# A change to a kernel

A Trainium2 kernel in raw Bass. Each change is traced through the code before it is run; then its result is given, and at the end why.

## The inputs

From the reference program:

~~~python
D_MODEL = 1024
BATCH = 1
SEQ = 256
DEPTH = 1
SB_HEADS = 8
SB_HEAD_DIM = 64
SB_WIDTH = SB_HEADS * SB_HEAD_DIM
SB_BLOCK = 128
POOL_WINDOWS = (2, 4, 8, 16)
POOL_GROUPS = 4
POOL_GROUP_DIM = 64
POOL_WIDTH = POOL_GROUPS * POOL_GROUP_DIM
GM_GROUPS = 4
GM_GROUP_DIM = 64
GM_WIDTH = GM_GROUPS * GM_GROUP_DIM
GM_CHUNK = 128
N_BRANCH = 3
D_FF = 4 * D_MODEL
RMS_EPS = 1e-6
IN_SIZES = (SB_WIDTH, SB_WIDTH, SB_WIDTH, POOL_WIDTH, GM_WIDTH, GM_WIDTH, N_BRANCH * D_MODEL)
D_IN = sum(IN_SIZES)
IN_SPLITS = tuple(int(s) for s in np.cumsum(IN_SIZES)[:-1])
DEPTH_2 = 2
N_MIXERS = 2
N_CONV_LAYERS = (DEPTH_2 + 1) // 2
N_ATTN_LAYERS = DEPTH_2 // 2
N_HEADS = 16
HEAD_DIM = D_MODEL // N_HEADS
MOBA_BLOCK = 256
MOBA_TOP_K = 3
Q_CHUNK = 64
CONV_WIDTH = 31
D_FF_2 = 4 * D_MODEL
N_MOD = 6
EPS = 1e-6
_drawn_inputs = setup_inputs
def setup_inputs(seed=0):
    out = dict(first_inputs(seed))
    for name, value in second_inputs(seed + 1).items():
        if name != "x":
            out[name + "_2"] = value
    return out
def setup_inputs(seed=0):
    import zlib
    import numpy as np
    out = dict(_drawn_inputs(seed))
    spreads = {}
    factors = {'gm_gain': 4.664,
     'b_spatial': 3.01,
     'mix_norm_g_2': 3.805,
     'conv_b_in_2': 8.0,
     'conv_dw_b_2': 8.0,
     'conv_ln_g_2': 4.692,
     'conv_ln_b_2': 8.0,
     'conv_b_out_2': 8.0,
     'attn_q_norm_g_2': 8.0,
     'attn_k_norm_g_2': 8.0}
    for name, (base, spread) in spreads.items():
        noise = np.random.default_rng([zlib.crc32(name.encode()), seed]).standard_normal(out[name].shape)
        drawn = base * np.exp(spread * noise) if base else spread * noise
        out[name] = __import__('jax').numpy.asarray(drawn.astype(out[name].dtype))
    for name, factor in factors.items():
        out[name] = (out[name] * factor).astype(out[name].dtype)
    return out
~~~

## The kernel

This version passes the check below. Parts that the changes do not touch are left out, as marked.

~~~python
from contextlib import ExitStack
import numpy as np
import concourse.bass as bass
from concourse import mybir
ALU = mybir.AluOpType
ACT = mybir.ActivationFunctionType
AX = mybir.AxisListType
F32 = mybir.dt.float32
F32R = mybir.dt.float32r
I32 = mybir.dt.int32
P = 128
SEQ = 256
TT = SEQ // P
D = 1024
KT = D // P
UNIT = 2048
RING = 4
# ... lines 18 to 21 left out
HD = 64
# ... lines 23 to 35 left out
U_QKV, U_WO = 105, 117
N_UNITS = 153
C_ID, C_ONE, C_TRI, C_M01, C_KEEP, C_NEG, C_DIST, C_SEL, C_END = 0, 128, 256, 384, 512, 640, 768, 1152, 1184
PARAMS = {}
# ... lines 40 to 46 left out
TAP_GROUPS = 8
CH = 32
STRIPS = P // CH
# ... lines 50 to 53 left out
REP_COLS = 4 * (TAP_GROUPS - 1) + SEQ
# ... lines 55 to 73 left out
def build_kernel(nc, x, w_in, w_pool, pool_scale, gm_gain, w_spatial, b_spatial, w_br_sb, w_br_pool,
# ... lines 75 to 80 left out
    with ctx:
# ... lines 82 to 84 left out
        def place(name, shape, dt=F32):
            at = size[0]
            size[0] += (nbytes(shape) + 31) // 32 * 32
            return nc.alloc_sbuf_tensor_at(name, shape, dt, offset=at)
        def area(name, n):
            start = size[0]
            size[0] += n
            def at(tile, offset, shape, dt=F32):
# ... lines 93 to 95 left out
        raw = place("raw", [P, RING, UNIT])
        hi = place("hi", [P, RING, UNIT], F32R)
        lo = place("lo", [P, RING, UNIT], F32R)
        X = place("X", [P, TT, D])
        hTh = place("hTh", [P, KT, SEQ], F32R)
        hTl = place("hTl", [P, KT, SEQ], F32R)
        hid_area = area("hid", 16384)
        cst = place("cst", [P, C_END])
        pcol = place("pcol", [P, N_PCOL])
        modT = place("modT", [P, 96])
        cond = place("cond", [P, 16])
# ... lines 107 to 109 left out
        ada_area = area("ada", 16384)
        row_area = area("rows", 12288)
        acc_area = area("acc", 2048)
# ... lines 113 to 116 left out
        ada_raw = ada_area("ada_raw", 0, [P, 2, 4, 512])
        ada_acc = acc_area("ada_acc", 0, [P, 512])
# ... lines 119 to 128 left out
        whole = big("whole", 24576, [P, KT, SEQ])
# ... lines 130 to 143 left out
        pp = row_area("pp", 2048, [P, 2, 16 + SEQ])
        pa = row_area("pa", 4224, [P, 2, 16 + SEQ])
        pb = row_area("pb", 6400, [P, 2, 16 + SEQ])
        gu = row_area("gu", 8576, [P, 2, SEQ])
        bsp = row_area("bsp", 10624, [P, 2, P])
        inv = big("inv", 22528, [P, 2, SEQ])
        u_pad = big("u_pad", 0, [P, 2, 2, U_COLS])
        taps4 = big("taps4", 4608, [P, 3, 2, STRIPS, REP_COLS])
        cmean = big("cmean", 32064, [P, SEQ])
        cacc = hid_area("cacc", 0, [P, KT, SEQ])
        cxc = hid_area("cxc", 8192, [P, KT, SEQ])
# ... lines 155 to 163 stand in the diff
        aS = hid_area("aS", 0, [P, 4, 2, 384])
        aT = big("aT", 24576, [P, 2, 2, 384])
        qT2 = ada_area("qT2", 0, [P, KT, SEQ])
        kT2 = ada_area("kT2", 8192, [P, KT, SEQ])
        ps = ctx.enter_context(nc.psum_tensor("ps", [P, 8, 512], F32))
# ... lines 169 to 175 left out
        sel = cst[:, C_SEL:C_SEL + CH]
        def par(name, j=0, n=1):
            at = PARAMS[name][0] + j
            return pcol[:, at:at + n]
        def sem(name):
            return ctx.enter_context(nc.semaphore(name))
        raw_landed = [sem(f"raw_landed{i}") for i in range(RING)]
        hi_made = sem("hi_made")
# ... lines 184 to 189 stand in the diff
        x_in = sem("x_in")
        cst_in = sem("cst_in")
# ... lines 192 to 222 left out
        row_kept = sem("row_kept")
# ... lines 224 to 255 left out
        sel_made = sem("sel_made")
        conv_pe = sem("conv_pe")
# ... lines 258 to 285 left out
        def split_hi(act, n, slot):
            act.wait_ge(raw_landed[slot], n_landed(n, slot))
            nc.scalar.activation(hi[:, slot], raw[:, slot], ACT.Copy).then_inc(hi_made, 1)
        def n_landed(n, slot):
            return (n - slot) * (16 // RING) + 16
        def split_lo(dve, n, slot, turn=False):
            dve.wait_ge(hi_made, n + 1)
# ... lines 293 to 304 stand in the diff
            if not isinstance(u, int) or u + RING < N_UNITS:
                split_hi(act, u + RING, slot_of(u, j))
        def dve_step(dve, u, j=None, turn=False):
            if not isinstance(u, int) or u + RING < N_UNITS:
                split_lo(dve, u + RING, slot_of(u, j), turn)
        def slot_of(u, j):
            return (u if j is None else j) % RING
        def load(sp, n, src, j=None):
            slot = slot_of(n, j)
            if not isinstance(n, int) or n >= RING:
                sp.wait_ge(lo_made, n - (RING - 1))
            dst = raw[:, slot].rearrange("p (k n) -> p k n", k=src.shape[1])
            sp.dma_start(dst, src).then_inc(raw_landed[slot], 16)
        def rows3(w):
            return w.rearrange("(k p) n -> p k n", p=P)
        def unit_w(pe, u, j, act_h, act_l, k0, bank, first, nk=4, half=None):
            slot = slot_of(u, j)
            pe.wait_ge(lo_made, u + 1)
# ... lines 323 to 337 left out
        def unit_x(pe, u, j, act_h, act_l, k0, outs, first, nk=4, cols=512, final=False, need=None):
            slot = slot_of(u, j)
            pe.wait_ge(lo_made, u + 1)
# ... lines 341 to 357 left out
        def transposes(pe, src, ready, diag=None):
# ... lines 359 to 371 left out
        def hT_act(act, fill, b, scale, bias, mod=None):
            if mod is None:
                for k in range(KT):
                    act.wait_ge(tr_done, 4 * fill + k // 2 + 1)
# ... lines 376 to 378 left out
            for f in (0, 2):
                act.wait_ge(tr_done, 4 * fill + f + 1)
# ... lines 381 to 389 left out
        def hT_dve(dve, fill, b, scale, bias, mod=None):
            if mod is None:
                for k in range(KT):
                    if k % 2 == 0:
                        dve.wait_ge(hT_hi, 8 * b + k + 2)
                    if scale is None:
                        nc.vector.tensor_tensor(hTl[:, k], tr_bank(k), hTh[:, k].bitcast(F32),
                                                ALU.subtract).then_inc(hT_lo, 1)
                    else:
                        nc.vector.scalar_tensor_tensor(out=hTl[:, k], in0=tr_bank(k), scalar=scale(k),
                                                       in1=hTh[:, k].bitcast(F32), op0=ALU.mult,
                                                       op1=ALU.subtract).then_inc(hT_lo, 1)
                return
            for f in (1, 3):
                dve.wait_ge(tr_done, 4 * fill + f + 1)
                for k in (2 * f, 2 * f + 1):
                    nc.vector.tensor_scalar(whole[:, k], tr_bank(k), scale(k), bias(k), ALU.mult,
                                            ALU.add).then_inc(whole_dve, 1)
                for k in range(2 * f - 2, 2 * f + 2):
# ... lines 409 to 411 left out
                    nc.vector.tensor_tensor(hTl[:, k], whole[:, k], hTh[:, k].bitcast(F32),
                                            ALU.subtract).then_inc(hT_lo, 1)
        links = {"dve": 0, "act": 0, "pool": 0}
        def link(dve, ins):
            links["dve"] += 1
            ins.then_inc(dve_chain, 1)
            dve.wait_ge(dve_chain, links["dve"])
        def link_act(act, ins):
            links["act"] += 1
            ins.then_inc(act_chain, 1)
            act.wait_ge(act_chain, links["act"])
        def link_pool(pool, ins):
            links["pool"] += 1
            ins.then_inc(pool_chain, 1)
# ... lines 426 to 447 left out
        def ss_col(post, c, tt=0, n=1):
            at = 4 * post + 2 * c + tt
            return stat[:, at:at + n]
        def rstd_col(post, tt=0, n=1):
            at = 8 + 2 * post + tt
            return stat[:, at:at + n]
        def rstd(dve, post, tt=0, n=1):
            at = 2 * post + tt
            rsqrt(dve, rstd_col(post, tt, n), ss_col(post, 0, tt, n), stat[:, 24 + at:24 + at + n],
                  stat[:, 16 + at:16 + at + n], D, ss_col(post, 1, tt, n))
        def mean_col(post, tt, n):
            at = 16 + 2 * post + tt
# ... lines 460 to 465 left out
        def rstd_fast(dve, root, post, tt, n):
            y, v, at = rstd_col(post, tt, n), mean_col(post, tt, n), 24 + 2 * post + tt
            a = stat[:, at:at + n]
            nc.vector.scalar_tensor_tensor(out=v, in0=ss_col(post, 0, tt, n), scalar=EPS,
                                           in1=ss_col(post, 1, tt, n), op0=ALU.add,
                                           op1=ALU.add).then_inc(mean_ok, 1)
# ... lines 472 to 479 left out
        def norm_act(act, norm, fill, b, free, scale, bias, mod=None, before=None):
# ... lines 481 to 507 left out
        def diagonals_dve(dve):
            i2, y2 = ident.unsqueeze(1).broadcast_to([P, TT, P]), rstd_col(0, 0, TT).unsqueeze(2)
            nc.vector.tensor_tensor(diag_n[:], i2, y2.broadcast_to([P, TT, P]), ALU.mult).then_inc(diag_ok, 1)
# ... lines 511 to 526 left out
        def stay_warm(n, bank=7):
            for _ in range(n):
                nc.tensor.matmul(ps[:, bank, 0:P], ones, ident, start=True, stop=True)
        def norm_pe(pe, norm):
            if norm == 4:
                pe.wait_ge(row_kept, 2)
# ... lines 533 to 556 left out
        def post_dve(dve, which, last, row):
            for q, (tt, c) in enumerate(QUARTERS):
# ... lines 559 to 562 left out
                if c:
# ... lines 564 to 567 left out
                    nc.vector.scalar_tensor_tensor(out=X[:, tt], in0=(y_tmp, sqr)[tt][:],
                                                   scalar=rstd_col(1, tt), in1=X[:, tt], op0=ALU.mult,
                                                   op1=ALU.add).then_inc(x_ver, 1)
        def gated_dve(dve, which, last, row, norm=True):
            for tt, c in QUARTERS:
# ... lines 573 to 575 left out
                ins = nc.vector.tensor_tensor(x, x, y, ALU.add)
                if c == 0:
                    ins.then_inc(x_half, 1)
                    dve.wait_ge(x_half, 2 * (which - 2) + tt + 1)
                    continue
                ins.then_inc(x_ver, 1)
# ... lines 582 to 588 stand in the diff
                                        modT[:, m:m + 1].broadcast_to([P, P]), ident,
                                        start=True, stop=True)
            last.then_inc(row_bc, 1)
        def keep_row(act, layer, i):
            act.wait_ge(row_bc, 2 * layer + i + 1)
            nc.scalar.activation((row_a, row_b)[i][:], pair(6).rearrange("p b n -> p (b n)"),
                                 ACT.Copy).then_inc(row_kept, 1)
        def hid(t, c):
            return t[:, 4 * (c % 2):4 * (c % 2) + 4]
        def mlp_pe(pe, m):
# ... lines 599 to 607 left out
            def first(c, u, j, chunk):
                pe.wait_ge(relu_done, chunk)
                unit_w(pe, u, j, hTh, hTl, 0, 4, True)
                unit_w(pe, u + 1, j + 1, hTh, hTl, 4, 4, False)
            def second(par_, u, j, chunk, after=(None, None), final=False):
                pe.wait_ge(hid_lo, chunk)
# ... lines 614 to 633 left out
        def mlp_act(act, m):
# ... lines 635 to 638 left out
            def hi_of(par_, chunk):
                act.wait_ge(sq_done, chunk + 1)
# ... lines 641 to 660 left out
        def mlp_pool(pool, m):
            def square(chunk, free):
                pool.wait_ge(relu_done, chunk + 1)
                if free:
                    pool.wait_ge(hid_lo, chunk)
                nc.gpsimd.tensor_tensor(sqr[:], relu[:], relu[:], ALU.mult).then_inc(sq_done, 1)
            square(8 * m, m > 0)
# ... lines 668 to 712 stand in the diff
                dve.wait_ge(hid_hi, chunk + 1)
                nc.vector.tensor_tensor(hid(hidl, par_).rearrange("p k n -> p (k n)"), sqr[:],
                                        hid(hidh, par_).rearrange("p k n -> p (k n)").bitcast(F32),
                                        ALU.subtract).then_inc(hid_lo, 1)
            dve_step(dve, u0)
            dve_step(dve, u0 + 1)
            ada_keep(dve, ADA_HEAD[m])
            lo_of(0, 8 * m)
# ... lines 721 to 727 stand in the diff
                    if ada is not None and j in (3, 7):
                        ada_keep(dve, ada[j // 7])
            with nc.vector.Fori(0, 3, 1) as i:
                body(8 * i + (u0 + 2), u0 + 2, range(8), 2 * i + (8 * m + 1),
# ... lines 732 to 738 stand in the diff
                if j == 2:
                    ada_keep(dve, ADA_TAIL[m])
        def mlp_sp(sp, m, w1, w2, ada_free):
            u0 = U_MLP[m]
            v1, v2 = rows3(w1), rows3(w2)
            def first(n, j, c, h):
                load(sp, n, v1[:, 4 * h:4 * h + 4, bass.ds(c * 512, 512)], j)
            def second(n, j, c, h):
                load(sp, n, v2[:, bass.ds(c * 4, 4), h * 512:h * 512 + 512], j)
            for h in range(2):
                first(u0 + h, u0 + h, 0, h)
            for h in range(2):
                first(u0 + 2 + h, u0 + 2 + h, 1, h)
            sp.wait_ge(*ada_free)
            for h in range(2):
                ada_load(sp, ADA_HEAD[m], h)
            for h in range(2):
                second(u0 + 4 + h, u0 + 4 + h, 0, h)
            with nc.sync.Fori(0, 3, 1) as i:
                n, s = 8 * i + (u0 + 6), u0 + 6
                for j in range(8):
                    c = 2 * i + (2, 1, 3, 2)[j // 2]
                    (first, second)[j // 2 % 2](n + j, s + j, c, j % 2)
                    if m < 2 and j % 2 == 0:
                        ada_load(sp, ada_loop(m, i)[j // 4], j // 2 % 2)
            for h in range(2):
                second(u0 + 30 + h, u0 + 30 + h, 7, h)
                ada_load(sp, ADA_TAIL[m], h)
        ada_bT = par("ada_b", 0, 96)
# ... lines 768 to 771 left out
        def s_col(pair_, j, n):
            at = 320 + 16 * (pair_ % 2) + j
# ... lines 774 to 784 left out
        CHUNKS = 4
# ... lines 786 to 788 left out
        def conv_lo(dve, k):
            dve.wait_ge(cs_y, k + 1)
            dve.wait_ge(hT_hi, 32 + k + 1)
            nc.vector.tensor_tensor(hTl[:, k], cxc[:, k], hTh[:, k].bitcast(F32),
                                    ALU.subtract).then_inc(hT_lo, 1)
# ... lines 794 to 801 left out
        def _(sp):
# ... lines 803 to 847 left out
            for q in range(TAP_GROUPS):
                n = min(4, TAPS - 4 * q)
                r = CH * (q % 4)
                sp.dma_start(dwrow[r:r + CH, q // 4, 0:CH * n].rearrange("g (s c) -> g s c", c=CH),
                             conv_dw_2[0, 4 * q:4 * q + n].rearrange("s (g c) -> g s c", c=CH)).then_inc(dw_in, 16)
            mlp_sp(sp, 0, w_ff_in[0], w_ff_out[0], (o_lo, 8))
            def cin(c, h):
                load(sp, U_CIN + 2 * c + h,
                     rows3(conv_w_in_2[0])[:, :, D * h + SEQ * c:D * h + SEQ * c + SEQ])
            def cout(c, h):
                load(sp, U_COUT + 2 * h + c, rows3(conv_w_out_2[0])[:, 4 * h:4 * h + 4, 512 * c:512 * c + 512])
# ... lines 859 to 865 stand in the diff
                                     u_pad[CH * j:CH * j + CH, c % 2, :, t:t + REP_COLS]).then_inc(
                                         taps_landed[c % 3], 16)
# ... lines 868 to 873 left out
            spread(1)
            for c in range(2):
# ... lines 876 to 888 stand in the diff
                sp.wait_ge(x_ver, 2 * 5 + tt + 1)
                sp.dma_start(out[0, tt * P:(tt + 1) * P, :], X[:, tt]).then_inc(out_sem, 16)
            sp.wait_ge(out_sem, 32)
        @block.tensor
        def _(pe):
# ... lines 894 to 942 left out
            def values(h):
# ... lines 944 to 947 left out
                r, at = slice(HD * (h % 2), HD * (h % 2) + HD), (h // 2 % 2) * SEQ
                v = slice(h * HD, h * HD + HD)
                mm(pe, ps[r, 7, at:at + SEQ], vS[:, 0, v], a[:, 0:SEQ], True)
                mm(pe, ps[r, 7, at + P:at + SEQ], vS[:, 1, v], a[:, SEQ:384]).then_inc(av_done, 1)
            for s in range(12):
                g = s // 2
                bank = chunk_bank(g)
# ... lines 955 to 969 left out
                if s == 9:
# ... lines 971 to 977 left out
                    for g4 in range(4):
                        r = slice(HD * (g4 % 2), HD * (g4 % 2) + HD)
                        for tt in range(TT):
                            at = (g4 // 2) * SEQ + tt * P
# ... lines 982 to 994 left out
            def square(first, b, whole=False, between=lambda: None):
                for c in range(2):
                    if c:
                        between()
                    for h in range(2):
                        if c == 0:
                            pe.wait_ge(hT_lo, 8 * b + (8 if whole else 4 * h + 4))
                        unit_x(pe, first + 2 * c + h, None, hTh, hTl, 4 * h,
                               lambda tt, _, c=c: y_bank(tt, c), h == 0, final=c == 1 and h == 1)
            def square_by_rows(first, b):
                for h in range(2):
                    for c in range(2):
                        unit_x(pe, first + 2 * h + c, None, hTh, hTl, 4 * h,
                               lambda tt, _, c=c: y_bank(tt, c), h == 0, final=c == 1 and h == 1,
                               need=8 * b if c == 0 else None)
            def conv_taps():
                pe.wait_ge(dw_in, 16 * TAP_GROUPS)
# ... lines 1012 to 1018 left out
            def conv_in(c):
                if c >= 2:
                    pe.wait_ge(u_ok, 2 * (c - 1))
                for h in range(2):
# ... lines 1023 to 1037 stand in the diff
                    mm(pe, ps[:, 4, 0:SEQ], ones, cacc[:, k], k == 0)
                for k in (2 * c, 2 * c + 1):
                    pe.wait_ge(cs_sq, k + 1)
                    last = mm(pe, ps[:, 4, SEQ:2 * SEQ], ones, cxc[:, k])
                return last
            norm_pe(pe, 2)
            pe.wait_ge(hT_lo, 28)
            conv_in(0)
# ... lines 1046 to 1051 stand in the diff
            for k in range(2):
                last = mm(pe, ps[:, 4, 0:SEQ], ones, cacc[:, k], k == 0)
# ... lines 1054 to 1064 stand in the diff
            square_by_rows(U_COUT, 4)
            norm_pe(pe, 3)
            mlp_pe(pe, 1)
            norm_pe(pe, 4)
            def qkv(c, between=lambda: None):
                if c >= 2:
                    pe.wait_ge(qk_kept, c - 1)
                for h in range(2):
                    if c == 0:
                        pe.wait_ge(hT_lo, 48 + 4 * h + 4)
                    unit_x(pe, U_QKV + 2 * c + h, None, hTh, hTl, 4 * h,
                           lambda tt, _: ps[:, chunk_bank(c) + tt], h == 0)
                    if h == 0:
                        between()
            def qk_transposes(src, first):
                pe.wait_ge(qk_n, 1 + first // 4)
                for f in range(4):
                    if first + f >= 2:
                        pe.wait_ge(qk_T, first + f - 1)
                    for k in (2 * f, 2 * f + 1):
                        for tt in range(TT):
                            at = (k % 2) * SEQ + tt * P
                            last = nc.tensor.transpose(ps[:, 6 + f % 2, at:at + P],
# ... lines 1088 to 1103 stand in the diff
                if s < PAIRS:
                    if s == 0:
# ... lines 1106 to 1108 left out
                    for i in range(2):
                        b, r = 4 + 2 * (s % 2) + i, slice(HD * i, HD * i + HD)
# ... lines 1111 to 1142 left out
        def _(act):
            for name, src in PAR_SRC:
                at, n = PARAMS[name]
                if at < P:
                    v = src.rearrange("a (k p) -> (a k) p", p=P)
                    act.dma_start(prow[at:at + n, 0], v).then_inc(par_in[0], 16)
# ... lines 1149 to 1155 left out
            nc.scalar.activation(cond[:, 8:16], par("c", 0, 8), ACT.Sigmoid).then_inc(cond_sig, 1)
# ... lines 1157 to 1162 left out
            act.wait_ge(ada_step, 8 + 8 * 2)
# ... lines 1164 to 1187 left out
            def o_split(k, bank, cols):
                nc.scalar.activation(hidh[:, k], ps[:, bank, cols], ACT.Copy).then_inc(o_hi, 1)
# ... lines 1190 to 1234 left out
            for c in range(4):
# ... lines 1236 to 1241 left out
                                         ACT.Sigmoid, bias=par("conv_b_in", 8 + 2 * c + i)).then_inc(glu_sig, 1)
                act_step(act, U_CIN + 2 * c + 1)
# ... lines 1244 to 1250 stand in the diff
            nc.scalar.preload_act_table_set(LN_EXP)
            act.wait_ge(first_sum, 1)
            nc.scalar.activation(cmean[:], ps[:, 4, 0:SEQ], ACT.Copy, scale=1.0 / SEQ).then_inc(first_mean, 1)
            for k in range(KT):
# ... lines 1255 to 1259 left out
            nc.scalar.activation(cshift[:], ps[:, 4, 0:SEQ], ACT.Copy, scale=1.0 / D).then_inc(shift_ok, 1)
            act.wait_ge(var_ok, 2)
            link_act(act, nc.scalar.activation(crstd[:], cvar[:], ACT.Ln))
            nc.scalar.activation(crstd[:], crstd[:], ACT.Exp, scale=-0.5).then_inc(ln_guess, 1)
# ... lines 1264 to 1325 left out
        def _(dve):
            nc.vector.sem_inc(ada_step, 8)
            nc.vector.sem_inc(ada_kept, 1)
# ... lines 1329 to 1397 left out
            for s in range(12):
                dve_step(dve, U_GATE + s)
                if 1 <= s < SB_HEADS + 1:
# ... lines 1401 to 1403 left out
                    nc.vector.tensor_tensor(t3, t3, ps[:, 6, 0:384], ALU.add).then_inc(arg_done, 1)
# ... lines 1405 to 1408 left out
                if s % 2 and s >= 3 and s < SB_HEADS + 2:
                    k = (s - 3) // 2
                    dve.wait_ge(o_hi, k + 1)
                    nc.vector.tensor_tensor(hidl[:, k], ps[:, 7, (k % 2) * SEQ:(k % 2 + 1) * SEQ],
                                            hidh[:, k].bitcast(F32), ALU.subtract).then_inc(o_lo, 1)
# ... lines 1414 to 1422 left out
            for k in range(2):
                dve.wait_ge(o_hi, 4 + k + 1)
                nc.vector.tensor_tensor(hidl[:, 6 + k], gt[:, 0, k * SEQ:(k + 1) * SEQ],
                                        hidh[:, 6 + k].bitcast(F32), ALU.subtract).then_inc(o_lo, 1)
            for k in range(2):
                dve.wait_ge(o_hi, 8)
                nc.vector.scalar_tensor_tensor(out=hidl[:, 4 + k], in0=ps[:, 5, k * SEQ:(k + 1) * SEQ],
                                               scalar=par("pool_scale", k), in1=hidh[:, 4 + k].bitcast(F32),
                                               op0=ALU.mult, op1=ALU.subtract).then_inc(o_lo, 1)
# ... lines 1432 to 1443 left out
            for c in range(2):
# ... lines 1445 to 1447 left out
                nc.vector.tensor_tensor(gate[:, c], gate[:, c], g, ALU.add).then_inc(merged, 1)
# ... lines 1449 to 1454 left out
            at, n = PARAMS["conv_dw"]
            link(dve, nc.vector.tensor_copy(pcol[:, at:at + n], ps[:, 6, 0:n]))
            no_tap = CH * (TAPS % 4)
            nc.vector.memset(pcol[no_tap:P, at + n - N_CH:at + n], 0.0).then_inc(dw_ok, 1)
# ... lines 1459 to 1462 left out
            late_steps(dve, U_OUT + 3, ADA_HEAD[0])
            mlp_dve(dve, 0)
            dve.wait_ge(row_b_in, 16)
            def mod_scales(layer, vec):
                sc = (layer * 6 + vec + 1) * 8
                g = par("mix_g" if vec == 0 else "mlp_g", 8 * layer, 8)
                link(dve, nc.vector.scalar_tensor_tensor(out=modT[:, sc:sc + 8], in0=modT[:, sc:sc + 8],
                                                         scalar=1.0, in1=g, op0=ALU.add, op1=ALU.mult))
                dve_inc(mod_ok)
# ... lines 1472 to 1478 stand in the diff
            mod_hT(3, 3, 0, 0, U_MLP[0] + 31)
            dve.wait_ge(tr_done, 16)
            link(dve, nc.vector.memset(u_pad[:, :, :, 0:PAD], 0.0))
            link(dve, nc.vector.memset(u_pad[:, :, :, PAD + SEQ:], 0.0))
            def glu(c):
                if c >= 2:
                    dve.wait_ge(*taps_in(c - 2))
                for i in range(2):
                    dve.wait_ge(glu_sig, 2 * c + i + 1)
                    nc.vector.scalar_tensor_tensor(
                        out=u_pad[:, c % 2, i, PAD:PAD + SEQ],
                        in0=ps[:, chunk_bank(c), i * SEQ:(i + 1) * SEQ],
                        scalar=par("conv_b_in", 2 * c + i), in1=csg[:, c % 2, i], op0=ALU.add,
                        op1=ALU.mult).then_inc(u_ok, 1)
            for c in range(CHUNKS):
# ... lines 1494 to 1509 stand in the diff
            dve.wait_ge(var_ok, 1)
            dve.wait_ge(shift_ok, 1)
            nc.vector.tensor_tensor(cvar[:], cvar[:], ctmp[:], ALU.subtract).then_inc(var_ok, 1)
            dve.wait_ge(shift_ok, 2)
            for k in range(2):
                nc.vector.tensor_tensor(cacc[:, k], cacc[:, k], cshift[:], ALU.subtract).then_inc(cs_xc, 1)
            dve.wait_ge(var_ok, 2)
            dve.wait_ge(ln_guess, 1)
            link(dve, nc.vector.tensor_tensor(ctmp[:], crstd[:], crstd[:], ALU.mult))
# ... lines 1519 to 1522 left out
            for k in range(KT + 2):
                if k < KT:
                    if k + 2 < KT:
                        nc.vector.tensor_tensor(cacc[:, k + 2], cacc[:, k + 2], cshift[:],
                                                ALU.subtract).then_inc(cs_xc, 1)
                    dve.wait_ge(cs_xc, KT + k + 1)
# ... lines 1529 to 1533 left out
            for u in range(U_COUT, U_COUT + 2):
                dve_step(dve, u, turn=u == U_COUT)
            dve.wait_ge(pool_x, 1)
            dve.wait_ge(row_kept, 1)
            mod_scales(0, 3)
            gated_dve(dve, 2, U_COUT + 3, row_a)
            mod_hT(4, 5, 0, 3, U_COUT + 3, ADA_HEAD[1])
            mlp_dve(dve, 1)
            mod_scales(1, 0)
            dve.wait_ge(row_kept, 2)
# ... lines 1544 to 1555 stand in the diff
                                            qsq[:].rearrange("p t (h d) -> p t h d", d=HD), AX.X,
                                            ALU.add).then_inc(qk_ss, 1)
                if c in (1, 3):
                    dve.wait_ge(qk_ss, c + 1)
                    dve.wait_ge(qk_kept, c + 1)
                    at = 32 * (c // 2)
                    cut = [slice(base + at, base + at + 32) for base in (128, 64, 256, 192)]
                    rsqrt(dve, *(stat[:, q] for q in cut), HD)
                    src = (Qs, Ks)[c // 2]
# ... lines 1565 to 1571 left out
            for s in range(PAIRS + 5):
                if s < PAIRS:
                    if s >= 4:
                        dve.wait_ge(s_tr, s - 3)
                    for i in range(2):
                        dve.wait_ge(s_z, 2 * s + i + 1)
                        slope = float(np.float32(2.0 ** (-8.0 * (2 * s + i + 1) / AT_HEADS))) / SCALE
                        nc.vector.scalar_tensor_tensor(out=aS[:, s % 4, i], in0=dist, scalar=slope,
                                                       in1=ps[:, 4 + 2 * (s % 2) + i, 0:384],
                                                       op0=ALU.mult, op1=ALU.add).then_inc(s_arg, 1)
                    dve.wait_ge(s_arg, 2 * s + 2)
                    for j, c in enumerate(query_tiles):
                        ins = nc.vector.tensor_reduce(s_col(s, 2 * j, 2), aS[:, s % 4, :, c], AX.X, ALU.max)
# ... lines 1585 to 1593 left out
                if s >= 5:
                    k = s - 5
                    dve.wait_ge(hT_hi, 56 + k + 1)
                    nc.vector.tensor_tensor(hTl[:, k], ps[:, k % 2, 0:SEQ], hTh[:, k].bitcast(F32),
                                            ALU.subtract).then_inc(hT_lo, 1)
# ... lines 1599 to 1601 left out
            dve.wait_ge(row_kept, 3)
# ... lines 1603 to 1605 left out
            dve.wait_ge(row_kept, 4)
            gated_dve(dve, 5, U_MLP[2] + 31, row_b, norm=False)
        @block.gpsimd
        def _(pool):
# ... lines 1610 to 1615 left out
            pool.wait_ge(ada_kept, 2 + 1)
            src = pp
            for g, w in enumerate(WINDOWS):
                dst, at = (pa, pb)[g % 2], w - 1
# ... lines 1620 to 1624 left out
                src = dst
            nc.gpsimd.tensor_tensor(pp[:, :, 16:], pool_mean[:], pp[:, :, 16:],
                                    ALU.subtract).then_inc(pool_in, 1)
            for c in range(2):
                pool.wait_ge(product_ok, c + 1)
                nc.gpsimd.tensor_tensor(gate[:, c], gate[:, c], gate[:, 2 + c], ALU.add).then_inc(two_merged, 1)
            pool.wait_ge(o_lo, 8)
            pool.dma_start(row_a[:], row(g_mix_post[0])).then_inc(row_a_in, 16)
            pool.dma_start(row_b[:], row(g_ff_post[0])).then_inc(row_b_in, 16)
# ... lines 1634 to 1648 stand in the diff
            link_pool(pool, nc.gpsimd.tensor_tensor(row_c[:], row_c[:], row_a[:], ALU.mult))
            for tt in range(TT):
# ... lines 1651 to 1658 stand in the diff
                    a = aS[:, k % 4, :, c]
                    y = s_col(k, 12 + 2 * j, 2).unsqueeze(2).broadcast_to([P, 2, c.stop - c.start])
                    nc.gpsimd.tensor_tensor(a, a, y, ALU.mult).then_inc(s_p, 1)
            mlp_pool(pool, 2)
_INS = ["x", "w_in", "w_pool", "pool_scale", "gm_gain", "w_spatial", "b_spatial", "w_br_sb", "w_br_pool",
        "w_br_gm", "w_out", "g_mix_pre", "g_mix_post", "g_ff_pre", "g_ff_post", "w_ff_in", "w_ff_out",
        "c_2", "ada_w_2", "ada_b_2", "mix_norm_g_2", "mlp_norm_g_2", "conv_w_in_2", "conv_b_in_2",
        "conv_dw_2", "conv_dw_b_2", "conv_ln_g_2", "conv_ln_b_2", "conv_w_out_2", "conv_b_out_2",
        "attn_w_qkv_2", "attn_q_norm_g_2", "attn_k_norm_g_2", "attn_w_o_2", "mlp_w1_2", "mlp_w2_2"]
# ... lines 1668 to 1683 left out
~~~

## The check

Each version is built for the chip and then run in the instruction-level simulator with its race detector on. The run must end, and the outputs must be finite and agree with the reference within bounds. A version can fail by a data race, a semaphore race, a deadlock, NaN or inf, wrong values, a read of memory that it has not written, or a refusal by the build. The simulator fills memory that was never written with NaN and refuses most reads of bytes that still belong to an earlier tile.

## Change 1, to the kernel above

~~~diff
--- before.py
+++ after.py
@@ -155,9 +155,10 @@
         cvar = hid_area("cvar", 14336, [P, SEQ])
         ctmp = hid_area("ctmp", 15360, [P, SEQ])
         csg = row_area("csg", 4096, [P, 2, 2, SEQ])
-        cshift = acc_area("cshift", 0, [P, SEQ])
-        crstd = acc_area("crstd", 1024, [P, SEQ])
-        dw_sel = ada_area("dw_sel", 0, [P, 2, TAP_GROUPS, 2 * STRIPS, CH])
+        cshift = row_area("cshift", 4096, [P, SEQ])
+        crstd = row_area("crstd", 5120, [P, SEQ])
+        dw_sel = ada_area("dw_sel", 8192, [P, 2, TAP_GROUPS, STRIPS, CH])
+        mid_acc = [hid_area("mid_acc0", 8192, [P, 512]), ada_acc, row_area("mid_acc2", 6144, [P, 512])]
         Qs = big("Qs", 0, [P, TT, D])
         Ks = big("Ks", 8192, [P, TT, D])
         Vs = big("Vs", 16384, [P, TT, D])
@@ -184,6 +185,7 @@
         lo_made = sem("lo_made")
         used = sem("used")
         ada_landed = [sem(f"ada_landed{i}") for i in range(2)]
+        mid_landed = sem("mid_landed")
         ada_step = sem("ada_step")
         ada_cols = sem("ada_cols")
         ada_kept = sem("ada_kept")
@@ -293,12 +295,6 @@
             if turn:
                 dve.wait_ge(lo_made, n)
             nc.vector.tensor_tensor(lo[:, slot], raw[:, slot], hi[:, slot].bitcast(F32),
-                                    ALU.subtract).then_inc(lo_made, 1)
-        def pool_step(pool, u):
-            n, slot = u + RING, u % RING
-            pool.wait_ge(hi_made, n + 1)
-            pool.wait_ge(lo_made, n)
-            nc.gpsimd.tensor_tensor(lo[:, slot], raw[:, slot], hi[:, slot].bitcast(F32),
                                     ALU.subtract).then_inc(lo_made, 1)
         def act_step(act, u, j=None):
             act.wait_ge(used, u + 1)
@@ -582,7 +578,7 @@
             if norm:
                 norm_dve(dve, which + 1)
         def gate_row(pe, layer, i):
-            pe.wait_ge(ada_kept, (10, 18, 18, 24)[2 * layer + i] + 1)
+            pe.wait_ge(ada_kept, (10, 21, 22, 24)[2 * layer + i] + 1)
             for k in range(KT):
                 m = layer * 48 + (2, 5)[i] * 8 + k
                 last = nc.tensor.matmul(ps[:, 6 + k // 4, (k % 4) * P:(k % 4 + 1) * P],
@@ -668,45 +664,62 @@
             with nc.gpsimd.Fori(1, 8, 1) as c:
                 square(c + 8 * m, True)
         ADA_IN = [(0, 0, 6), (1, 0, 7)]
-        ADA_QKV = [(18 + q, 1, 6 + q) for q in range(4)]
-        ADA_HEAD = ((2, 0, 8), (10, 0, 10), (22, 1, 10))
-        ADA_TAIL = ((9, 0, 9), (17, 0, 11), (23, 1, 11))
+        ADA_MID = [(10 + q, 1, 6 + q) for q in range(3)]
+        ADA_QKV = (21, 1, 9)
+        ADA_HEAD = ((2, 0, 8), (13, 0, 10), (22, 1, 10))
+        ADA_TAIL = ((9, 0, 9), (20, 0, 11), (23, 1, 11))
+        MID_FIRST, MID_PAST = ADA_MID[0][0], ADA_MID[0][0] + len(ADA_MID)
+        STEPS_BEFORE_MID = 8 + 8 * MID_FIRST
         def ada_loop(m, i):
-            return [(2 * i + (8 * m + 3 + q), m, 2 * i + q) for q in range(2)]
+            return [(2 * i + (11 * m + 3 + q), m, 2 * i + q) for q in range(2)]
+        def skip(m):
+            return len(ADA_MID) if m else 0
+        def mid_load(pool, q, h):
+            at = 2 * q + h
+            _, layer, c = ADA_MID[q]
+            pool.wait_ge(ada_step, STEPS_BEFORE_MID + 4 * at - (0 if at else 4))
+            src = rows3(ada_w_2[layer])[:, 4 * h:4 * h + 4, c * 512:c * 512 + 512]
+            pool.dma_start(ada_raw[:, 0], src).then_inc(mid_landed, 16)
         def ada_load(sp, chunk, h):
             number, layer, c = chunk
             sp.wait_ge(ada_step, number * 8 + (4 * h + 4))
             src = rows3(ada_w_2[layer])[:, 4 * h:4 * h + 4, bass.ds(c * 512, 512)]
             sp.dma_start(ada_raw[:, h], src).then_inc(ada_landed[h], 16)
-        def ada_sum(pe, number):
+        def ada_sum(pe, number, acc=None, bank=6):
+            acc = ada_acc if acc is None else acc
             pe.wait_ge(ada_step, number * 8 + 16)
             pe.wait_ge(ada_kept, number + 1)
             for q in range(4):
-                last = nc.tensor.matmul(ps[:, 6, q:q + 1], ada_acc[:, q * P:(q + 1) * P],
+                last = nc.tensor.matmul(ps[:, bank, q:q + 1], acc[:, q * P:(q + 1) * P],
                                         ones[:, 0:1], start=True, stop=True)
             last.then_inc(ada_cols, 1)
-        def ada_unit(dve, number, h):
-            dve.wait_ge(ada_landed[h], number * 16 + 16)
+        def ada_unit(dve, number, h, skipped=0):
+            dve.wait_ge(ada_landed[h], (number - skipped) * 16 + 16)
+            ada_half(dve, number, h, ada_raw[:, h], ada_acc)
+        def mid_unit(dve, q, h):
+            dve.wait_ge(mid_landed, 16 * (2 * q + h + 1))
+            ada_half(dve, ADA_MID[q][0], h, ada_raw[:, 0], mid_acc[q])
+        def ada_half(dve, number, h, rows, acc):
             for k in range(4):
                 step = number * 8 + (8 + 4 * h + k)
-                w, s = ada_raw[:, h, k], cond[:, 4 * h + k:4 * h + k + 1]
+                w, s = rows[:, k], cond[:, 4 * h + k:4 * h + k + 1]
                 if h == 0 and k == 0:
-                    ins = nc.vector.tensor_scalar(ada_acc[:], w, s, None, ALU.mult)
+                    ins = nc.vector.tensor_scalar(acc[:], w, s, None, ALU.mult)
                 else:
                     dve.wait_ge(ada_step, step)
-                    ins = nc.vector.scalar_tensor_tensor(out=ada_acc[:], in0=w, scalar=s, in1=ada_acc[:],
+                    ins = nc.vector.scalar_tensor_tensor(out=acc[:], in0=w, scalar=s, in1=acc[:],
                                                          op0=ALU.mult, op1=ALU.add)
                 ins.then_inc(ada_step, 1)
-        def late_steps(dve, last, chunk):
+        def late_steps(dve, last, chunk, skipped=0):
             for h in range(2):
                 if chunk is not None:
-                    ada_unit(dve, chunk[0], h)
+                    ada_unit(dve, chunk[0], h, skipped)
                 dve_step(dve, last - 1 + h)
-        def ada_keep(dve, chunk):
+        def ada_keep(dve, chunk, bank=6):
             number, layer, c = chunk
             dve.wait_ge(ada_cols, number + 1)
             at = bass.ds(c * 4 + 48 * layer, 4)
-            nc.vector.tensor_tensor(modT[:, at], ps[:, 6, 0:4], ada_bT[:, at], ALU.add).then_inc(ada_kept, 1)
+            nc.vector.tensor_tensor(modT[:, at], ps[:, bank, 0:4], ada_bT[:, at], ALU.add).then_inc(ada_kept, 1)
         def mlp_dve(dve, m):
             u0 = U_MLP[m]
             def lo_of(par_, chunk):
@@ -721,7 +734,7 @@
             def body(u, s, js, chunk, ada):
                 for j in js:
                     if ada is not None and j % 2 == 0:
-                        ada_unit(dve, ada[j // 4][0], j // 2 % 2)
+                        ada_unit(dve, ada[j // 4][0], j // 2 % 2, skip(m))
                     dve_step(dve, u + j, j=s + j)
                     if j % 4 == 1:
                         lo_of(1 - j // 4, chunk + j // 4)
@@ -732,7 +745,7 @@
                      ada_loop(m, i) if m < 2 else None)
             for j in range(4 if m < 2 else 3):
                 if j < 2:
-                    ada_unit(dve, ADA_TAIL[m][0], j)
+                    ada_unit(dve, ADA_TAIL[m][0], j, skip(m))
                 dve_step(dve, u0 + 26 + j)
                 if j == 1:
                     lo_of(1, 8 * m + 7)
@@ -859,7 +872,7 @@
             def spread(c):
                 sp.wait_ge(u_ok, 2 * c + 2)
                 if c == 3:
-                    sp.wait_ge(conv_pe, 1)
+                    sp.wait_ge(conv_pe, 2)
                 for j in range(STRIPS):
                     for t in range(4):
                         sp.dma_start(taps4[CH * t:CH * t + CH, c % 3, :, j, :],
@@ -876,13 +889,13 @@
                 cout(c, 1)
             spread(2)
             spread(3)
-            mlp_sp(sp, 1, mlp_w1_2[0], mlp_w2_2[0], (conv_pe, CHUNKS))
+            mlp_sp(sp, 1, mlp_w1_2[0], mlp_w2_2[0], (conv_pe, KT))
             for c in range(6):
                 for h in range(2):
                     load(sp, U_QKV + 2 * c + h,
                          rows3(attn_w_qkv_2[0])[:, 4 * h:4 * h + 4, 512 * c:512 * c + 512])
-                    if 2 <= c:
-                        ada_load(sp, ADA_QKV[c - 2], h)
+                    if c == 0:
+                        ada_load(sp, ADA_QKV, h)
             square(U_WO, attn_w_o_2[0])
             mlp_sp(sp, 2, mlp_w1_2[1], mlp_w2_2[1], (s_z, AT_HEADS))
             for tt in range(TT):
@@ -1023,15 +1036,14 @@
                     unit_w(pe, U_CIN + 2 * c + h, None, hTh, hTl, 0, chunk_bank(c) + h, True, nk=8,
                            half=(hT_lo, 32) if c == h == 0 else None)
             def conv(c):
-                pe.wait_ge(sel_made, c + 1)
                 pe.wait_ge(*taps_in(c))
                 for kk in range(2):
+                    pe.wait_ge(sel_made, 2 * c + kk + 1)
                     for q in range(TAP_GROUPS):
                         for j in range(STRIPS):
                             last = mm(pe, ps[CH * j:CH * j + CH, 4 + c, kk * SEQ:(kk + 1) * SEQ],
-                                      dw_sel[:, c % 2, q, STRIPS * kk + j],
-                                      taps4[:, c % 3, kk, j, 4 * q:4 * q + SEQ], q == 0)
-                last.then_inc(conv_pe, 1)
+                                      dw_sel[:, kk, q, j], taps4[:, c % 3, kk, j, 4 * q:4 * q + SEQ], q == 0)
+                    last.then_inc(conv_pe, 1)
             def moments(c):
                 for k in (2 * c, 2 * c + 1):
                     pe.wait_ge(cs_xc, k + 1)
@@ -1046,6 +1058,8 @@
             gate_row(pe, 0, 0)
             conv_in(1)
             conv_in(2)
+            pe.wait_ge(row_kept, 1)
+            ada_sum(pe, ADA_MID[0][0], mid_acc[0], 7)
             conv(0)
             conv_in(3)
             pe.wait_ge(conv_kept, 2)
@@ -1054,11 +1068,13 @@
             last.then_inc(first_sum, 1)
             conv(1)
             pe.wait_ge(first_mean, 1)
+            ada_sum(pe, ADA_MID[1][0], mid_acc[1], 7)
             moments(0)
-            pe.wait_ge(row_kept, 1)
             conv(2)
             moments(1)
+            pe.wait_ge(ada_kept, MID_FIRST + 2 + 1)
             conv(3)
+            ada_sum(pe, ADA_MID[2][0], mid_acc[2], 0)
             moments(2)
             moments(3).then_inc(cs_sum, 1)
             stay_warm(18)
@@ -1088,16 +1104,15 @@
                                                        src[:, tt, k * P:(k + 1) * P], ident)
                     last.then_inc(qk_tr, 1)
             def first_unit_done():
-                ada_sum(pe, ADA_QKV[0][0])
-                pe.wait_ge(ada_kept, 18 + 2)
+                ada_sum(pe, ADA_QKV[0])
+                pe.wait_ge(ada_kept, ADA_QKV[0] + 2)
                 gate_row(pe, 1, 0)
             qkv(0)
             qkv(1, first_unit_done)
             pe.wait_ge(row_kept, 3)
-            qkv(2, lambda: ada_sum(pe, ADA_QKV[1][0]))
-            qkv(3, lambda: ada_sum(pe, ADA_QKV[2][0]))
-            qkv(4, lambda: ada_sum(pe, ADA_QKV[3][0]))
-            pe.wait_ge(ada_kept, 22 + 1)
+            qkv(2)
+            qkv(3)
+            qkv(4)
             qk_transposes(Qs, 0)
             qkv(5, lambda: qk_transposes(Ks, 4))
             for s in range(PAIRS + 4):
@@ -1244,7 +1259,7 @@
                 if c == 0:
                     keep_row(act, 0, 0)
                 if c == 2:
-                    act.wait_ge(conv_pe, 1)
+                    act.wait_ge(conv_pe, 2)
                     for k in range(2):
                         nc.scalar.activation(cacc[:, k], ps[:, 4, k * SEQ:(k + 1) * SEQ], ACT.Identity,
                                              bias=par("conv_dw_b", k)).then_inc(conv_kept, 1)
@@ -1472,7 +1487,7 @@
             def mod_hT(fill, b, layer, vec, last, chunk=None):
                 hT_dve(dve, fill, b, lambda k: mod_scale(layer, vec, k),
                        lambda k: mod_shift(layer, vec, k), mod=fill - 3)
-                late_steps(dve, last, chunk)
+                late_steps(dve, last, chunk, skip(fill - 3))
             mod_scales(0, 0)
             post_dve(dve, 1, U_MLP[0] + 31, row_b)
             norm_dve(dve, 2)
@@ -1494,16 +1509,24 @@
                 dve_step(dve, U_CIN + 2 * c)
                 glu(c)
                 dve_step(dve, U_CIN + 2 * c + 1)
+                mid_unit(dve, c // 2, c % 2)
+                if c == 2:
+                    ada_keep(dve, ADA_MID[0], 7)
             dve.wait_ge(first_mean, 1)
             for k in range(KT):
                 if k < 2:
                     nc.vector.tensor_tensor(cacc[:, k], cacc[:, k], cmean[:], ALU.subtract).then_inc(cs_xc, 1)
                 else:
-                    dve.wait_ge(conv_pe, k // 2 + 1)
+                    dve.wait_ge(conv_pe, 2 * (k // 2) + 2)
                     nc.vector.scalar_tensor_tensor(
                         out=cacc[:, k], in0=ps[:, 4 + k // 2, (k % 2) * SEQ:(k % 2 + 1) * SEQ],
                         scalar=par("conv_dw_b", k), in1=cmean[:], op0=ALU.add,
                         op1=ALU.subtract).then_inc(cs_xc, 1)
+                if k == 1:
+                    ada_keep(dve, ADA_MID[1], 7)
+                if k in (1, 3):
+                    mid_unit(dve, 2, k // 2)
+            ada_keep(dve, ADA_MID[2], 0)
             dve.wait_ge(cs_sum, 1)
             nc.vector.tensor_scalar(cvar[:], ps[:, 4, SEQ:2 * SEQ], 1.0 / D, EPS, ALU.mult,
                                     ALU.add).then_inc(var_ok, 1)
@@ -1544,12 +1567,12 @@
             gated_dve(dve, 3, U_MLP[1] + 31, row_b)
             mod_hT(5, 6, 1, 0, U_MLP[1] + 31)
             for c in range(6):
-                if 1 <= c < 5:
-                    ada_keep(dve, ADA_QKV[c - 1])
-                dve_step(dve, U_QKV + 2 * c, turn=c > 0)
-                if c < 4:
-                    for h in range(2):
-                        ada_unit(dve, ADA_QKV[c][0], h)
+                if c == 1:
+                    ada_keep(dve, ADA_QKV)
+                for h in range(2):
+                    dve_step(dve, U_QKV + 2 * c + h)
+                    if c == 0:
+                        ada_unit(dve, ADA_QKV[0], h, skip(1))
                 if c < 4:
                     dve.wait_ge(qk_sq, c + 1)
                     nc.vector.tensor_reduce(stat[:, 64 + 16 * c:80 + 16 * c].rearrange("p (t h) -> p t h", t=TT),
@@ -1634,15 +1657,28 @@
             pool.dma_start(row_c[:], row(conv_b_out_2[0])).then_inc(row_c_in, 16)
             mlp_pool(pool, 0)
             pool.wait_ge(dw_ok, 1)
-            pool.wait_ge(ada_step, 8 + 8 * (ADA_TAIL[0][0] + 1))
+            mid_load(pool, 0, 0)
+            pool.wait_ge(ada_step, STEPS_BEFORE_MID)
             dw = par("conv_dw", 0, TAP_GROUPS * N_CH).rearrange("p (q g) -> p q g", q=TAP_GROUPS)
-            s4 = sel.unsqueeze(1).unsqueeze(1).broadcast_to([P, TAP_GROUPS, 2 * STRIPS, CH])
-            for c in range(CHUNKS):
-                if c >= 2:
-                    pool.wait_ge(conv_pe, c - 1)
-                g = slice(2 * STRIPS * c, 2 * STRIPS * (c + 1))
-                w = dw[:, :, g].unsqueeze(3).broadcast_to([P, TAP_GROUPS, 2 * STRIPS, CH])
-                nc.gpsimd.tensor_tensor(dw_sel[:, c % 2], s4, w, ALU.mult).then_inc(sel_made, 1)
+            s4 = sel.unsqueeze(1).unsqueeze(1).broadcast_to([P, TAP_GROUPS, STRIPS, CH])
+            def stationaries(k):
+                if k >= 2:
+                    pool.wait_ge(conv_pe, k - 1)
+                w = dw[:, :, STRIPS * k:STRIPS * (k + 1)].unsqueeze(3).broadcast_to([P, TAP_GROUPS, STRIPS, CH])
+                nc.gpsimd.tensor_tensor(dw_sel[:, k % 2], s4, w, ALU.mult).then_inc(sel_made, 1)
+            stationaries(0)
+            stationaries(1)
+            mid_load(pool, 0, 1)
+            mid_load(pool, 1, 0)
+            stationaries(2)
+            stationaries(3)
+            mid_load(pool, 1, 1)
+            mid_load(pool, 2, 0)
+            stationaries(4)
+            stationaries(5)
+            mid_load(pool, 2, 1)
+            stationaries(6)
+            stationaries(7)
             pool.wait_ge(row_kept, 1)
             pool.wait_ge(row_c_in, 16)
             pool.wait_ge(tr_done, 16)
@@ -1651,8 +1687,6 @@
                 link_pool(pool, nc.gpsimd.tensor_tensor(X[:, tt], X[:, tt], row_c[:], ALU.add))
             nc.gpsimd.sem_inc(pool_x, 1)
             mlp_pool(pool, 1)
-            for c in range(6):
-                pool_step(pool, U_QKV + 2 * c + 1)
             for k in range(PAIRS):
                 pool.wait_ge(s_recip, k + 1)
                 for j, c in enumerate(query_tiles):
~~~

### Trace

1. Hunks in order.
 - Placement: `cshift`/`crstd` go to rows 4096..6144. `dw_sel` becomes [P,2,8,4,32] = 8192 B at ada 8192. `mid_acc` is hid 8192, `ada_acc` and rows 6144.
 - Semaphores and helpers: `mid_landed` is new, `pool_step` is removed.
 - `gate_row` thresholds become 10, 21, 22, 24.
 - Ada numbering: MID 10..12, HEAD[1] 13, loop 14..19, TAIL[1] 20, QKV 21. New helpers include `mid_load`, `mid_unit`, `ada_half`; `ada_unit` and `late_steps` get a `skipped` argument, `ada_sum` and `ada_keep` a `bank` argument.
 - SP: `spread(3)` waits `conv_pe` 2, `mlp_sp(1)` waits `conv_pe` KT = 8, and one QKV ada chunk remains.
 - PE: `conv` signals per half; `ada_sum` of 10 and 11 in bank 7, of 12 in bank 0.
 - ACT: `conv_pe` 2. DVE: mid units and keeps in the conv phase, both QKV steps. Pool: eight `stationaries` with six `mid_load` calls.

2. Numbering. `ada_step` starts at 8, so chunk n finished means 8+8(n+1). Chunks 0..9 finished gives 88 = `STEPS_BEFORE_MID`. `ada_loop(1,i)` gives 14+2i+q, so 14..19. Layer 1 chunks 0..5, 6..8, 9, 10, 11 are each covered once. `ada_kept` starts at 1, so chunk n kept means n+2. `gate_row(0,1)` waits 22, which is chunk 20 kept. `gate_row(1,0)` waits 23 (chunk 21), and `gate_row(1,1)` waits 25 (chunk 23). The column numbers agree.

3. Landing counts. Chunk 13 waits `(13-3)*16+16` = 176, the 11th load on that semaphore after chunks 0..9. `mod_hT(4, ..., ADA_HEAD[1])` passes `skip(1)` = 3, and chunk 21 passes `skip(1)`. On `mid_landed`, load `at`+1 waits for `ada_step` 88+4(at+1), which follows consumption of load `at`. Only one such DMA is in flight, so the multiples of 16 are unambiguous.

4. `dw_sel` against `ada_raw`. `ada_raw` is 16384 B: half 0 is 0..8192, half 1 is 8192..16384. `dw_sel` covers exactly half 1. Pool waits 88 before its first write, so chunk 9's half 1 has been read. `mid_load(0,0)` waits 84, which is chunk 9's half 0 read. `stationaries(k)` waits `conv_pe` k-1, the half that used slot k%2 two turns before. PE reads `dw_sel[:, kk]` after `sel_made` 2c+kk+1. Slice 4k with k = 2c+kk equals the old 8c+4kk. These close.

5. Accumulators. `mid_acc0` is `cxc[:, 0:2]`; PE reads it in `ada_sum(10)`, and DVE keeps that result at c=2 before `first_mean` lets `cs_xc` begin. `mid_acc2` is `csg[:,1]`, last read in `glu(3)` by DVE itself, with semaphore waits between. `cshift` and `crstd` cover `csg[:,0]`, last read in `glu(2)`. ACT writes them only after the `cs_xc` work and moments. `ada_acc` is written again by chunk 13 after chunk 11 was kept. No conflict in printed lines.

6. PSUM. Bank 7 held the gate row; PE waits `row_kept` 1 before `ada_sum(10)`. `ada_sum(11)` waits `ada_kept` 12, so DVE has read chunk 10. `conv(3)` writes bank 7 after `ada_kept` 13, so chunk 11 has been read. `ada_sum(12)` waits `ada_step` 112, which DVE reaches after every `glu`. `moments` keeps bank 4. No bank has two engines at once here.

7. Does the interleaving deadlock?
 - DVE c=0,1 take mid units (0,0) and (0,1). The second load sits behind stationaries 0 and 1, which have no `conv_pe` wait.
 - At c=2, `mid_unit(1,0)` needs `ada_step` 96, already reached. The keep needs `ada_sum(10)`, behind `conv_in(2)`, which needs `u_ok` 2.
 - At c=3, the load for (1,1) is behind stationaries 2 and 3, needing `conv_pe` 1 and 2 from `conv(0)`, which needs nothing from c=3.
 - Load (2,0) waits 104. Load (2,1) is behind stationaries 4 and 5 (`conv_pe` 3, 4) and waits 108.
 - `conv(3)` needs `sel_made` 7, 8 and `ada_kept` 13, all reachable. DVE waits `conv_pe` 4, 6, 8 for its k pairs. No cycle.

8. QKV steps. DVE now also makes odd units. At c=5, `dve_step(U_QKV+11)` needs the second half of `qkv(5)`, behind `qk_transposes(Ks, 4)` and its `qk_T` waits. The `qk_T` producer and DVE lines 1565 to 1571 are left out; no finding rests there. For c=1, `ada_keep(ADA_QKV)` needs `ada_sum(21)`, which needs only DVE c=0 units. That closes.

9. When may SP overwrite `ada_raw[:, 0]` for chunk 13? `ada_load` waits `number * 8 + (4 * h + 4)`: for chunk 13, h=0, that is 108. The formula assumes the previous user of half 0 was half 0 of chunk 12. But every mid load writes half 0: `pool.dma_start(ada_raw[:, 0], src)` for both h. Chunk 12's second part is loaded once `ada_step` is 88+20 = 108, and `mid_unit(2,1)` reads it through steps 108 to 112. The SP threshold is the very value that permits the last mid load.

10. Does another SP wait cover it?
 - The ring loads just before it: U_QKV = 105 and 32 units per MLP give `u0` = 73. The last `first` load, n=76, waits `lo_made` 73, so units 0..72. Unit 72 comes from `dve_step(68)`, which is `U_CIN+7` in the c=3 turn, before any mid unit of chunk 12.
 - `ada_free` is `conv_pe` 8. PE before that has `moments(1)` with `cs_xc` 4, and the fourth increment is the k=3 instruction issued before `mid_unit(dve, 2, k // 2)`. `ada_kept` 13 is chunk 11, kept at k=1.
 - `sel_made` 8 comes from Pool after it issued load (2,1); issuing is not landing, and `mid_landed` is awaited only by DVE.
 - `ada_sum(12)`, whose wait is 112, stands after `conv(3)`, so its order does not reach the increment `conv_pe` 8.

11. Could queue order help? The mid DMA is on the gpsimd queue and chunk 13's on SP. The Trainium skill's DMA page says DMAs are not ordered by queue or engine and that only the full completion count shows landing. So SP's write of `ada_raw[:, 0]` is unordered both with the landing of load (2,1) and with the four DVE reads of `mid_unit(2,1)`. In typical timing `conv(3)` may be long enough that the bytes are already read, leaving values right, but no semaphore expresses it.

12. Half 1 of chunk 13 writes bytes 8192 up, where `dw_sel` was. `conv_pe` 8 follows the last stationary read, so that closes.

13. Weighing. Numbering, banks, accumulator aliases and the printed wait graph hold. The fault met first is SP's chunk 13 load into `ada_raw[:, 0]`, gated at 108 and `conv_pe` 8, against chunk 12's second part in the same bytes until 112. It is a missing order on every schedule, though an actual overlap is only possible. The expected report is a data race. The remaining doubt is whether the detector counts an ordering that only timing gives.

Verdict before the run: it fails with a data race (chance of passing: 27 in 100).

### Result

The version failed with a data race.

~~~text
RaceCondition: Single-core race (core 0)
WRITE(ada_raw_64) without proper synchronization with prior op WRITE(ada_raw_64) that updates mid_landed to 96, but this WRITE only waited on mid_landed >= 80. Both are SDMA packets (numbered per (queue, engine) ring, over the whole run, in the order their producers registered them): prior is packets on SWDGE queue 0 (qPoolDynamic) engines 0,1,2,3,4,5,6,7,8,9,10,11,12,13,14,15 (#8 on engine 0); current is packets on HWDGE queue of SP (qSPDynamicHW) engines 0,1,2,3,4,5,6,7,8,9,10,11,12,13,14,15 (#187 on engine 0): different DMA queues, and nothing but a waited semaphore orders packets across qu [cut]
Prior Instruction I-8414 :  PL DMACopy wait:S[ada_step]>=108 out=[dt.float32@ada_raw_64_set:[[4096, 128], [512, 4], [1, 512]]] in=[dt.float32@in_ada_w_2_set+9441280:[[6144, 128], [786432, 4], [1, 512]]] queue=qPoolDynamic mode=Copy oob_is_err=True cce_op=AluOpType.bypass single_packet=False ant_dge_precooked=False  update:S[mid_landed]+=16
Current Instruction I-463 :  SP DMACopy wait:S[ada_step]>=108 out=[dt.float32@ada_raw_64_set:[[4096, 128], [512, 4], [1, 512]]] in=[dt.float32@in_ada_w_2_set+5120:[[6144, 128], [786432, 4], [1, 512]]] queue=qSPDynamicHW mode=Copy oob_is_err=True cce_op=AluOpType.bypass single_packet=False ant_dge_precooked=True  update:S[ada_landed0]+=16
~~~

## Trying a fix

Step 9 found this: the current SP write is chunk 13's half 0, gated at `ada_step` 108. The prior Pool write is load (2,1), raising `mid_landed` to 96. SP needs 8 + 8 * `MID_PAST` = 112, best waited for once after `ada_free`; other printed half-0 thresholds match.

~~~diff
--- before.py
+++ after.py
@@ -764,4 +764,6 @@
                 first(u0 + 2 + h, u0 + 2 + h, 1, h)
             sp.wait_ge(*ada_free)
+            if m == 1:
+                sp.wait_ge(ada_step, 8 + 8 * MID_PAST)
             for h in range(2):
                 ada_load(sp, ADA_HEAD[m], h)
~~~

At 112 `mid_unit(2,1)` has awaited `mid_landed` 96 and finished its four reads, so both orders reach SP. DVE reaches 112 before any unit that SP has yet to load, so the wait closes no cycle. The main doubt lies later: DVE now makes the odd QKV units, and the `qk_T` producer is left out, as are some users of the row area that now holds `crstd`. Chance of passing: 80 in 100.

The patched version passed the check.

The pass confirms that the missing order was the only fault this check met; the patched version was not run on a chip. The patch cures it: SP's first load of chunk 13 now starts only after chunk 12's last read. It gives up only that load's earlier start, since the load of half 1 already waited for 112. The same wait could stand inside `ada_load` for that chunk. The forecast's doubt over the QKV steps and the row area rested on left-out lines; the run raised no fault there.

## Why change 1 failed

The deciding rule is on the Trainium skill's DMA page: queue or engine does not order two DMA writes to the same bytes from different queues, and a wait for the first one's full completion count, made directly or through a chain of semaphores, does. Before the change each half of a chunk had its own place, so the threshold in `ada_load` meant that the previous user of that half had been read. A chip lacks the order too; late landing or early overwriting would mix weight rows in chunk 12 or 13. How often timing hides it is not run.

The trace in hindsight. The forecast was right, by the real cause. Steps 9 and 10 decided it: the shared threshold on one half, then the search through SP's other waits. Step 11 named both the landing of load (2,1) and DVE's reads; the message confirms the landing, and the reads were not reported separately. The result settles step 13's doubt: the detector does demand a waited order. Step 8 rested partly on left-out lines for `qk_T`; the patched version keeps those QKV lines and ends, so no deadlock lay there.

To carry over. When a double-buffered area lends one half to a new series of DMAs, recompute the next ordinary load's reuse threshold against the last borrower of that half, and check whether any other wait before it implies landing and last read, not just issue.
